# A change to a kernel

A Trainium2 kernel in Tile for eight cores. Each change is traced through the code before it is run; then its result is given, and at the end why.

## The inputs

From the reference program:

~~~python
D_MODEL = 1024
BATCH = 1
SEQ = 256
DEPTH = 2
HEAD_DIM = 64
N_BRANCH = 4
BRANCH_WIDTH = D_MODEL // N_BRANCH
N_META = 16
BLOCK = 128
N_FRONT_PAD = BLOCK - N_META
SB_HEADS = BRANCH_WIDTH // HEAD_DIM
GLA_HEADS = BRANCH_WIDTH // HEAD_DIM
GLA_DK = HEAD_DIM // 2
GLA_DV = HEAD_DIM
GLA_LOW_RANK = 16
GLA_GATE_NORMALIZER = 16.0
ML_HEADS = BRANCH_WIDTH // HEAD_DIM
ML_DH = HEAD_DIM
CONV_WIDTH = 4
RET_HEADS = BRANCH_WIDTH // HEAD_DIM
RET_DH = HEAD_DIM
D_FF = -(-8 * D_MODEL // (3 * 256)) * 256
ROPE_BASE = 10000.0
NORM_EPS = 1e-6
IN_SPLIT_SIZES = (
    BRANCH_WIDTH, BRANCH_WIDTH, BRANCH_WIDTH,
    GLA_HEADS * GLA_DK, GLA_HEADS * GLA_DK, GLA_HEADS * GLA_DV,
    GLA_HEADS * GLA_DV, GLA_LOW_RANK,
    2 * BRANCH_WIDTH, BRANCH_WIDTH, ML_HEADS, ML_HEADS, BRANCH_WIDTH,
    BRANCH_WIDTH, BRANCH_WIDTH, BRANCH_WIDTH, BRANCH_WIDTH,
    N_BRANCH * D_MODEL,
)
IN_WIDTH = sum(IN_SPLIT_SIZES)
kernel_name = "hybrid_sb_gla_mlstm_retnet_block"
def setup_float32(seed: int = 0) -> dict:
    key = jax.random.key(0)
    ks = jax.random.split(key, 24)
    def nrm(k, shape, scale):
        return jax.random.normal(k, shape, F32) * scale
    def gain(k, shape):
        return 1.0 + 0.02 * jax.random.normal(k, shape, F32)
    return {
        'x': nrm(ks[0], (BATCH, SEQ, D_MODEL), 1.0),
        'meta_tokens': nrm(ks[1], (N_META, D_MODEL), 1.0),
        'norm_mix_pre': gain(ks[2], (DEPTH, D_MODEL)),
        'norm_mix_post': gain(ks[3], (DEPTH, D_MODEL)),
        'norm_ffn_pre': gain(ks[4], (DEPTH, D_MODEL)),
        'norm_ffn_post': gain(ks[5], (DEPTH, D_MODEL)),
        'w_in': nrm(ks[6], (DEPTH, D_MODEL, IN_WIDTH), D_MODEL ** -0.5),
        'gla_w_gate_up': nrm(ks[7], (DEPTH, GLA_LOW_RANK, GLA_HEADS * GLA_DK), GLA_LOW_RANK ** -0.5),
        'gla_b_gate': nrm(ks[8], (DEPTH, GLA_HEADS * GLA_DK), 0.1),
        'gla_norm': gain(ks[9], (DEPTH, GLA_HEADS * GLA_DV)),
        'ml_conv': nrm(ks[10], (DEPTH, CONV_WIDTH, 2 * BRANCH_WIDTH), CONV_WIDTH ** -0.5),
        'ml_b_i': nrm(ks[11], (DEPTH, ML_HEADS), 0.1),
        'ml_b_f': jnp.linspace(3.0, 6.0, ML_HEADS, dtype=F32)[None, :] + nrm(ks[12], (DEPTH, ML_HEADS), 0.1),
        'ml_norm': gain(ks[13], (DEPTH, BRANCH_WIDTH)),
        'ret_norm': gain(ks[14], (DEPTH, BRANCH_WIDTH)),
        'w_branch': nrm(ks[15], (DEPTH, N_BRANCH, BRANCH_WIDTH, D_MODEL), BRANCH_WIDTH ** -0.5),
        'b_merge': nrm(ks[16], (DEPTH, N_BRANCH, D_MODEL), 0.1),
        'w_out': nrm(ks[17], (DEPTH, D_MODEL, D_MODEL), D_MODEL ** -0.5),
        'ffn_w_gate': nrm(ks[18], (DEPTH, D_MODEL, D_FF), D_MODEL ** -0.5),
        'ffn_w_up': nrm(ks[19], (DEPTH, D_MODEL, D_FF), D_MODEL ** -0.5),
        'ffn_w_down': nrm(ks[20], (DEPTH, D_FF, D_MODEL), D_FF ** -0.5),
    }
def setup_float32(seed=0):
    import zlib
    import numpy as np
    out = dict(_drawn_inputs(seed))
    spreads = {}
    factors = {'norm_ffn_post': 2.962,
     'gla_norm': 16.744,
     'ml_b_i': 64.0,
     'ml_norm': 18.404,
     'ret_norm': 18.164}
    for name, (base, spread) in spreads.items():
        noise = np.random.default_rng([zlib.crc32(name.encode()), seed]).standard_normal(out[name].shape)
        drawn = base * np.exp(spread * noise) if base else spread * noise
        out[name] = __import__('jax').numpy.asarray(drawn.astype(out[name].dtype))
    for name, factor in factors.items():
        out[name] = (out[name] * factor).astype(out[name].dtype)
    return out
def setup_inputs():
    return {k: jnp.asarray(v).astype(jnp.bfloat16) for k, v in setup_float32(0).items()}
~~~

## The kernel

This version passes the check below. Parts that the changes do not touch are left out, as marked.

~~~python
import contextlib
import numpy as np
import ml_dtypes
from concourse import mybir
import concourse.bass as bass
BF = mybir.dt.bfloat16
F32 = mybir.dt.float32
A = mybir.ActivationFunctionType
O = mybir.AluOpType
ALL = ("core_a", "core_b", "hbm")
L = 2
GR = [slice(0, 3), slice(3, 6), slice(6, 8)]
T = 272
Q = 136
KCOLS = [(0, 136), (60, 136), (120, 136)]
SOFF = [0, 136, 212]
KSZ = [128, 128, 16]
NS = 228
NEG = -30000.0
C_ID, C_SA, C_SB, C_NU, C_MS, C_MI, C_II, C_P01, C_BD = 0, 128, 162, 196, 324, 552, 780, 908, 1136
C_W = 1264
CB_N = 1329
F_D, F_R = 0, 228
CF_N = 636
def _consts():
    cb = np.zeros((8, 128, CB_N), np.float32)
    cf = np.zeros((8, 128, CF_N), np.float32)
    j = np.arange(Q)
    k = np.arange(128)
    for c in range(8):
        h, half = c // 2, c % 2
        pos = j + 68 if half else np.where(j < 68, j, j + 136)
        gam = np.log1p(-np.exp2(-5.0 - h))
        cb[c, :, C_ID:C_ID + 128] = np.eye(128)
        cb[c, :, C_NU:C_NU + 128] = -(k[:, None] >= k[None, :]).astype(np.float32)
        for b in range(3):
            lo, hi = KCOLS[b]
            kp = (128 * b + k)[:, None]
            qp = pos[None, lo:hi]
            real = kp < T
            s = slice(SOFF[b], SOFF[b] + hi - lo)
            strict = (kp < qp) & real
            incl = (kp <= qp) & real
            cb[c, :, C_MS:C_MS + NS][:, s] = np.where(strict, 0, NEG)
            cb[c, :, C_MI:C_MI + NS][:, s] = np.where(incl, 0, NEG)
            cb[c, :, C_P01:C_P01 + NS][:, s] = incl
            cf[c, :, F_D:F_D + NS][:, s] = np.where(incl, np.exp(gam * np.maximum(qp - kp, 0)), 0) * 0.125
        own0 = 1.0 if c == 0 else 0.0
        cb[c, :34, C_SA:C_SA + 34] = np.eye(34) * own0
        cb[c, :34, C_SB:C_SB + 34] = np.eye(34) * (1 - own0)
        cb[c, :, C_II:C_II + 128] = np.where(k[:, None] < 64, k[:, None] == k[None, :] % 64, (k[:, None] - 32) % 64 == k[None, :] % 64)
        cb[c, :, C_BD:C_BD + 128] = (k[:, None] // 64 == k[None, :] // 64) / 64.0
        inv = 10000.0 ** (-np.arange(32) / 32.0)
        p = np.concatenate([np.arange(T), pos])
        ang = inv[:, None] * p[None, :]
        cs, sn = np.cos(ang), np.sin(ang)
        cf[c, :, F_R:F_R + 272] = np.concatenate([cs, cs, sn, -sn], 0)[:, :272]
        cf[c, :, F_R + 272:F_R + 408] = np.concatenate([cs, cs, -sn, sn], 0)[:, 272:]
        cb[c, 52 + h, C_W + 32] = 1.0
        cb[c, 48 + h, C_W + 64] = 1.0
    return cb.astype(ml_dtypes.bfloat16), cf
def input_shard_spec():
    return {
        "w_branch": (None, None, None, ALL),
        "b_merge": (None, None, ALL),
        "ffn_w_gate": (None, None, ALL),
        "ffn_w_up": (None, None, ALL),
        "ffn_w_down": (None, ALL, None),
    }
def kernel(tc, ins, outs):
    nc = tc.nc
    v, s, g, pe, sy = nc.vector, nc.scalar, nc.gpsimd, nc.tensor, nc.sync
    act = s.activation
    cbh, cfh = _consts()
    cbd = nc.inline_tensor(cbh, name="cb_tab")
    cfd = nc.inline_tensor(cfh, name="cf_tab")
    pid = nc.partition_id()
    h = pid // 2
    half = pid % 2
    why = "follows from the core index, which is 0 to 7"
    xoff = nc.s_assert_within(pid * 34 - ((pid + 7) // 8) * 16, 0, 222, skip_runtime_bounds_check_because=why)
    q0 = nc.s_assert_within(half * 68, 0, 68, skip_runtime_bounds_check_because=why)
    q1 = nc.s_assert_within(204 - q0, 136, 204, skip_runtime_bounds_check_because=why)
    G = [list(range(8))]
    W = 1056
    with tc.sbuf_pool(name="cst", bufs=1) as cp, tc.sbuf_pool(name="wk", bufs=1) as wk, \
            tc.psum_pool(name="ps", bufs=1) as pp:
        def ps(tag, bufs, dt=F32, n=512):
            return pp.tile([128, n], dt, tag=tag, bufs=bufs, name=tag)
        CB = cp.tile([128, CB_N], BF, name="CB")
        CF = cp.tile([128, CF_N], F32, name="CF")
        xa = cp.tile([34, 1024], BF, name="xa")
        xb = cp.tile([34, 1024], BF, name="xb")
        PA = cp.tile([16, 128], BF, name="PA")
        PT = cp.tile([80, 128], BF, name="PT")
        PC = cp.tile([128, 96], F32, name="PC")
        x, meta = ins["x"], ins["meta_tokens"]
        cb0 = cbd[:][bass.ds(pid, 1)].rearrange("o p f -> (o p) f")
        s.dma_start(out=xa[0:16], in_=meta[:, :])
        s.dma_start(out=xb[:], in_=x[0, bass.ds(xoff, 34), :])
        sy.dma_start(out=CB[:, 0:C_NU], in_=cb0[:, 0:C_NU])
        s.preload_act_table_set("natural_log_exp_and_others")
        sy.dma_start(out=xa[16:34], in_=x[0, 0:18, :])
        sy.dma_start(out=PA[:], in_=ins["norm_mix_pre"][:, :].rearrange("l (k c) -> (l k) c", c=128))
        g.memset(PT[:], 0.0)
        def gate_load(l):
            sy.dma_start(out=Wxs[l][48:56, :], in_=cb0[48:56, C_W:C_W + 65])
            sy.dma_start(out=Wxs[l][32:48, 0:32], in_=ins["gla_w_gate_up"][l, :, bass.ds(h * 32, 32)])
        def load_params():
            for i, nm in enumerate(["norm_mix_post", "norm_ffn_pre", "norm_ffn_post"]):
                sy.dma_start(out=PT[16 * i:16 * i + 16], in_=ins[nm][:, :].rearrange("l (k c) -> (l k) c", c=128))
            sy.dma_start(out=PT[48:56], in_=ins["b_merge"][:, :, :].rearrange("l n c -> (l n) c"))
        def load_params2():
            mc = ins["ml_conv"][:, :, :].rearrange("l j c -> (l j) c")
            g.dma_start(out=PT[56:64, 0:64], in_=mc[:, bass.ds(h * 64, 64)])
            g.dma_start(out=PT[56:64, 64:128], in_=mc[:, bass.ds(h * 64 + 256, 64)])
            g.dma_start(out=PT[68:70, 0:32], in_=ins["gla_b_gate"][:, bass.ds(h * 32, 32)])
            g.dma_start(out=PT[68:70, 32:33], in_=ins["ml_b_f"][:, bass.ds(h, 1)])
            g.dma_start(out=PT[68:70, 64:65], in_=ins["ml_b_i"][:, bass.ds(h, 1)])
            g.dma_start(out=PT[64:66, 0:64], in_=ins["gla_norm"][:, bass.ds(h * 64, 64)])
            g.dma_start(out=PT[64:66, 64:128], in_=ins["ml_norm"][:, bass.ds(h * 64, 64)])
            g.dma_start(out=PT[66:68, 0:64], in_=ins["ret_norm"][:, bass.ds(h * 64, 64)])
        win = ins["w_in"]
        wA, wM, wB, wO, wG, wU, wD = ([] for _ in range(7))
        Wxs = [cp.tile([64, 65], BF, name=f"Wx{l}") for l in range(L)]
        for l in range(L):
            wA.append(cp.tile([128, 8, W], BF, name=f"wA{l}"))
            wM.append(cp.tile([128, 8, 4, 128], BF, name=f"wM{l}"))
            wB.append(cp.tile([128, 2, 4, 128], BF, name=f"wB{l}"))
            wO.append([cp.tile([128, 8, 512], BF, name=f"wO{i}", tag=f"wO{i}", bufs=1) for i in range(2)])
            wG.append(cp.tile([128, 8, 352], BF, name=f"wG{l}"))
            wU.append(cp.tile([128, 8, 352], BF, name=f"wU{l}"))
            wD.append(cp.tile([128, 3, 1024], BF, name=f"wD{l}"))
        def attn_loads(l):
            w = wA[l]
            def ld(dst, n, src):
                sy.dma_start(out=w[:, :, dst:dst + n], in_=win[l, :, src].rearrange("(k p) c -> p k c", p=128))
            def hd(base, n=64):
                return bass.ds(h * n + base, n)
            out = [lambda a=a: ld(*a) for a in [
                (64, 64, hd(256)), (0, 32, hd(896, 32)), (32, 16, slice(1536, 1552)), (48, 8, slice(2320, 2328)),
                (256, 64, hd(1552)), (320, 64, hd(1808)), (576, 64, hd(0)), (512, 64, hd(3352)),
                (128, 64, hd(2840)), (640, 64, hd(2584)), (192, 32, hd(768, 32)), (384, 64, hd(1280)), (448, 64, hd(2328)),
                (800, 64, hd(512)), (864, 64, hd(1024)), (928, 64, hd(2064)), (992, 64, hd(3096))]]
            return out
        def merge_load(l, n):
            sy.dma_start(out=wM[l][:, :, n, :], in_=win[l, :, bass.ds(pid * 128 + 3608 + n * 1024, 128)].rearrange("(k p) c -> p k c", p=128))
        def branch_load(l):
            wb = ins["w_branch"]
            for n, (base, blk) in enumerate([(64, 1), (0, 0), (64, 0), (0, 1)]):
                sy.dma_start(out=wB[l][base:base + 64, blk], in_=wb[l, n].rearrange("(h d) c -> d h c", d=64))
        def out_load(l, i, parts=(0, 4), n=4):
            for k0 in parts:
                sy.dma_start(out=wO[l][i][:, k0:k0 + n], in_=ins["w_out"][l, k0 * 128:(k0 + n) * 128, i * 512:(i + 1) * 512].rearrange("(k p) c -> p k c", p=128))
        def ffn_load(l):
            for wt, nm in ((wG, "ffn_w_gate"), (wU, "ffn_w_up")):
                for k0 in (0, 4):
                    sy.dma_start(out=wt[l][:, k0:k0 + 4], in_=ins[nm][l, k0 * 128:(k0 + 4) * 128].rearrange("(k p) c -> p k c", p=128))
        def down_load(l):
            sy.dma_start(out=wD[l][:, 0:2], in_=ins["ffn_w_down"][l, 0:256].rearrange("(k p) c -> p k c", p=128))
            sy.dma_start(out=wD[l][0:96, 2], in_=ins["ffn_w_down"][l, 256:352])
        ones = cp.tile([128, 128], BF, name="ones")
        v.memset(ones[:], 1.0)
        onew = cp.tile([128, 256], BF, name="onew")
        v.memset(onew[:], 1.0)
        for l in range(L):
            v.memset(Wxs[l][32:64, :], 0.0)
            v.memset(wA[l][:, :, 56:64], 0.0)
        load_params2()
        la = attn_loads(0)
        cfc = cfd[:][bass.ds(pid, 1)].rearrange("o p f -> (o p) f")
        for i in range(8):
            la[i]()
            if i == 5:
                gate_load(0)
                load_params()
        sy.dma_start(out=CB[:, C_NU:C_P01], in_=cb0[:, C_NU:C_P01])
        for i in (8, 9, 10):
            la[i]()
        sy.dma_start(out=CF[:, F_R:CF_N], in_=cfc[:, F_R:CF_N])
        for i in (13, 14, 15, 16, 11, 12):
            la[i]()
        sy.dma_start(out=CB[:, C_P01:C_W], in_=cb0[:, C_P01:C_W])
        sy.dma_start(out=CF[:, 0:F_R], in_=cfc[:, 0:F_R])
        for n in (3, 2, 1, 0):
            merge_load(0, n)
        branch_load(0)
        out_load(0, 0, (0, 2, 4), 2)
        ident = CB[:, C_ID:C_ID + 128]
        negU = CB[:, C_NU:C_NU + 128]
        ms = CB[:, C_MS:C_MS + NS]
        mi = CB[:, C_MI:C_MI + NS]
        p01 = CB[:, C_P01:C_P01 + NS].bitcast(mybir.dt.int16)
        II = CB[:, C_II:C_II + 128]
        BD = CB[:, C_BD:C_BD + 128]
        Dret = CF[:, F_D:F_D + NS]
        RT = CF[:, F_R:F_R + 408]
        negones = cp.tile([128, 128], BF, name="negones")
        v.memset(negones[:], -1.0)
        onesm = cp.tile([128, 128], BF, name="onesm")
        v.memset(onesm[:], 1.0 / 1024)
        eps = cp.tile([128, 1], F32, name="eps")
        v.memset(eps[:], 1e-6)
        sbk = cp.tile([128, 384], BF, name="sbk")
        glk = cp.tile([32, 384], BF, name="glk")
        mlk = cp.tile([64, 384 + Q], BF, name="mlk")
        rtk = cp.tile([128, 384], BF, name="rtk")
        DK = cp.tile([65, 384], F32, name="DK")
        DQ = cp.tile([65, Q], F32, name="DQ")
        xr = cp.tile([128, 275], BF, name="xr")
        for t in (sbk, glk, rtk):
            v.memset(t[:, 272:384], 0.0)
        v.memset(mlk[:, 272:384], 0.0)
        v.memset(xr[:, 0:3], 0.0)
        v.memset(DK[:], 0.0)
        v.memset(DQ[:], 0.0)
        v.memset(DK[32:33, :], 1.0)
        v.memset(DQ[64:65, :], 1.0)
        Wcs = [cp.tile([128, 4, 128], BF, name=f"Wc{l}") for l in range(L)]
        identf = cp.tile([128, 128], F32, name="identf")
        g.tensor_copy(identf[:], ident)
        pgl = cp.tile([128, NS], BF, name="pgl")
        v.memset(pgl[:], 0.0)
        D2 = cp.tile([128, Q], F32, name="D2")
        v.memset(D2[:], 1.0)
        hn = [[cp.tile([128, 4, 272], BF, name=f"hn{l}{i}") for i in range(2)] for l in range(L)]
        fT = [[cp.tile([128, 4, 272], BF, name=f"fT{l}{i}") for i in range(2)] for l in range(L)]
        ya = [[cp.tile([128, 8, Q], BF, name=f"ya{l}{i}") for i in range(2)] for l in range(L)]
        ma = [cp.tile([128, 8, 34], BF, name=f"ma{l}") for l in range(L)]
        pa = [[cp.tile([128, 8, (c.stop - c.start) * 34], BF, name=f"pa{l}{i}") for i, c in enumerate(GR)] for l in range(L)]
        shared = [t[:] for t in hn[0] + hn[1] + fT[0] + fT[1] + ya[0] + ya[1] + ma + pa[0]]
        def warm(n, tag=("gt", 1)):
            t = ps(*tag)
            for _ in range(n):
                pe.matmul(t[:, 0:256], lhsT=ones[:], rhs=onew[:], start=True, stop=True)
        def col(i):
            return PC[:, i:i + 1]
        def gain(i, l):
            return PC[:, i * 16 + 8 * l:i * 16 + 8 * l + 8].unsqueeze(2).to_broadcast([128, 8, 34])
        with contextlib.ExitStack() as stk:
            stk.enter_context(tc.manual_schedule(engines={mybir.EngineType.PE, mybir.EngineType.SP}))
            cc = stk.enter_context(tc.collective(replica_groups=G, shared_outs=shared, sems=17))
            sems = list(cc.sems)
            def xchg(dst, src, **kw):
                sem = sems.pop(0)
                inc = cc.remote_dma_broadcast_einops(dst, src, remote_sem=sem, **kw)
                return sem, inc, dst
            def arrive(x3):
                cc.wait_inc(x3[0], x3[1], acquire=[x3[2]])
            hT = cp.tile([128, 8, 34], F32, name="hT")
# ... lines 251 to 254 left out
            for k in range(8):
                pe.matmul(hv[:, k, :], lhsT=xa[:, k * 128:(k + 1) * 128], rhs=CB[0:34, C_SA:C_SA + 34], start=True, stop=False)
                pe.matmul(hv[:, k, :], lhsT=xb[:, k * 128:(k + 1) * 128], rhs=CB[0:34, C_SB:C_SB + 34], start=False, stop=True)
            v.tensor_copy(hT[:], hv)
            pe.transpose(pt_ps[:, 0:16], PA[:, :], ident[0:16, 0:16])
            v.tensor_copy(PC[:, 0:16], pt_ps[:, 0:16])
            mhe = wk.tile([128, 34], F32, name="mhe")
            hg = wk.tile([128, 8, 34], F32, name="hg")
            def over_k(ap):
                return ap.unsqueeze(1).to_broadcast([128, 8, 34])
            def mean_mm(out, src):
                for k in range(8):
                    pe.matmul(out, lhsT=onesm[:], rhs=src[:, k], start=(k == 0), stop=(k == 7))
            def send(src, r, dst):
                x3s = []
                for i in range(2):
                    hb = wk.tile([128, 4, 34], BF, name=f"hb{i}")
                    v.tensor_tensor(hb[:], src[:, 4 * i:4 * i + 4], over_k(r)[:, 4 * i:4 * i + 4], O.mult)
                    x3 = xchg(dst[i][:].rearrange("p k (r f) -> p k r f", r=8), hb[:], repeat="R p k f -> S p k R f")
                    x3s.append((x3[0], x3[1], dst[i][:]))
                return x3s
            def mark(dst, src):
                g.tensor_copy(dst, src)
            def two_norms(parts, gi, l, gj, lj, dst):
                AE = mybir.EngineType
                two = tc.manual_schedule(engines={AE.PE, AE.DVE, AE.Activation, AE.Pool, AE.SP})
                two.__enter__()
                sq = wk.tile([128, 8, 34], BF, name="sq")
                pg = wk.tile([128, 8, 34], F32, name="pg")
                pgg = wk.tile([128, 8, 34], F32, name="pgg")
                cd = wk.tile([128, 8, 2, 34], BF, name="cd")
                hs2 = wk.tile([128, 8, 34], F32, name="hs2")
                se, u, xx, lt, r1 = (wk.tile([128, 34], F32, name=nm) for nm in ("se", "u", "xx", "lt", "r1"))
# ... lines 288 to 305 left out
                for k in range(8):
                    pe.matmul(m2v, lhsT=onesm[:], rhs=cd[:, k], start=(k == 0), stop=(k == 7))
                act(lt[:], mp[:, 0:34], A.Ln, bias=eps[:])
                act(se[:], lt[:], A.Exp, scale=0.5)
                v.scalar_tensor_tensor(u[:], mp[:, 0:34], 1e-6, mhe[:], O.add, O.mult)
                v.tensor_tensor(hs2[:], hg[:], over_k(se[:]), O.mult)
# ... lines 312 to 314 left out
                v.tensor_scalar(xx[:], xx[:], 1e-30, None, O.max)
                act(u[:], xx[:], A.Ln)
                act(u[:], u[:], A.Exp, scale=-0.5)
                for i in (0, 4):
                    v.tensor_tensor(hs2[:, i:i + 4], hs2[:, i:i + 4], pgg[:, i:i + 4], O.add)
                x3s = send(hs2, u[:], dst)
                act(r1[:], lt[:], A.Exp, scale=-0.5)
                act(lt[:], lt[:], A.Exp, scale=-1.0)
                v.tensor_tensor(pg[:], pg[:], over_k(r1[:]), O.mult)
                v.tensor_tensor(hT[:], hT[:], pg[:], O.add)
# ... lines 325 to 331 left out
            sq = wk.tile([128, 8, 34], BF, name="sq")
# ... lines 333 to 335 left out
            r0_ = wk.tile([128, 34], F32, name="r1")
            act(r0_[:], mp[:, 0:34], A.Ln, bias=eps[:])
            act(r0_[:], r0_[:], A.Exp, scale=-0.5)
            v.tensor_scalar(mhe[:], mp[:, 0:34], 1e-6, None, O.add)
            warm(13)
            for x3 in send(hg, r0_[:], hn[0]):
                arrive(x3)
            for l in range(L):
                w = wA[l]
                H = hn[l]
                Wx, Wc = Wxs[l], Wcs[l]
                bias = PC[:, 84 + l:85 + l]
                hq = wk.tile([128, 8, Q], BF, name="hq")
                for i in range(2):
                    v.tensor_copy(hq[:, 4 * i:4 * i + 4, 0:68], H[i][:, :, bass.ds(q0, 68)])
                    v.tensor_copy(hq[:, 4 * i:4 * i + 4, 68:136], H[i][:, :, bass.ds(q1, 68)])
                def projA(c0, n=128, t=None, ks=range(8)):
                    if t is None:
                        t = ps("pj", 3)
                    for k in ks:
                        pe.matmul(t[0:n, 0:272], lhsT=w[:, k, c0:c0 + n], rhs=H[k // 4][:, k % 4, :], start=(k == 0), stop=(k == 7))
                    return t
                def projB(t, o0, c0, n=128):
                    for k in range(8):
                        pe.matmul(t[0:n, o0:o0 + Q], lhsT=w[:, k, c0:c0 + n], rhs=hq[:, k, :], start=(k == 0), stop=(k == 7))
                def scores(t, kt, qt, base, n, first=True, last=True):
                    for b in range(3):
                        lo, hi = KCOLS[b]
                        pe.matmul(t[:, SOFF[b]:SOFF[b] + hi - lo], lhsT=kt[base:base + n, b * 128:(b + 1) * 128],
                                  rhs=qt[:, lo:hi], start=first, stop=(b == 2) if last is None else last)
                def pv(out, vt, c0, p):
                    for b in range(3):
                        lo, hi = KCOLS[b]
                        pe.matmul(out[:, lo:hi], lhsT=vt[0:KSZ[b], b, c0:c0 + 64],
                                  rhs=p[0:KSZ[b], SOFF[b]:SOFF[b] + hi - lo], start=(b == 0), stop=(b == 2))
                V = wk.tile([128, 3, 256], BF, name="V")
                def projV(b):
                    vp = ps("pj", 3)
                    n = KSZ[b]
                    for k in range(8):
                        pe.matmul(vp[0:n, 0:256], lhsT=H[k // 4][:, k % 4, 128 * b:128 * b + n], rhs=w[:, k, 800:1056], start=(k == 0), stop=(k == 7))
                    if b != 1:
                        act(V[0:n, b, :], vp[0:n, 0:256], A.Copy)
                    else:
                        v.tensor_copy(V[0:n, b, :], vp[0:n, 0:256])
                mg = wk.tile([128, 4, 272], F32, name="mg", bufs=1)
                def merge_mm(n, t=None, ks=range(8)):
                    if t is None:
                        t = ps("pj", 3)
                    for k in ks:
                        pe.matmul(t[:, 0:272], lhsT=wM[l][:, k, n, :], rhs=H[k // 4][:, k % 4, :], start=(k == 0), stop=(k == 7))
                    return t
                def merge_gate(n, t):
                    act(mg[:, n, :], t[:, 0:272], A.Sigmoid, bias=col(64 + 4 * l + n))
                g.tensor_copy(w[:, :, 704:736], w[:, :, 672:704])
                g.tensor_copy(w[:, :, 736:768], w[:, :, 640:672])
                AE = mybir.EngineType
                att = tc.manual_schedule(engines={AE.PE, AE.DVE, AE.Activation, AE.SP})
                att.__enter__()
                a1 = projA(0, ks=range(4))
                a3 = projA(256, ks=range(4))
                projA(0, t=a1, ks=range(4, 8))
                projA(256, t=a3, ks=range(4, 8))
                ch = wk.tile([64, 272], BF, name="ch")
                cl = wk.tile([64, 272], BF, name="cl")
                gk = wk.tile([32, 272], F32, name="gk")
                sbq = wk.tile([128, Q], BF, name="sbq")
                act(ch[32:56, :], a1[32:56, 0:272], A.Copy)
                act(xr[:, 3:275], a3[:, 0:272], A.Copy)
                if l:
                    gp = ps("gt", 1)
                    projB(gp, Q, 512)
                    act(sbq[64:128, :], gp[64:128, Q:2 * Q], A.Copy, scale=0.125)
                v.tensor_tensor(cl[32:56, :], a1[32:56, 0:272], ch[32:56, :], O.subtract)
                if l == 0:
                    pt2 = ps("po", 2, BF, 1024)
                    pe.transpose(pt2[:, 0:80], PT[:, :], ident[0:80, 0:80])
                    v.tensor_copy(PC[:, 16:96], pt2[:, 0:80])
                    g.tensor_tensor(hg[:], hT[:], gain(2, 0), O.mult)
                    for ll in range(L):
                        for j in range(4):
                            (v if ll == 0 else g).tensor_scalar(Wcs[ll][:, j, :], ident, col(72 + 4 * ll + j), None, O.mult)
                if l:
                    v.tensor_copy(sbk[64:128, 0:272], a1[64:128, 0:272])
                    v.tensor_copy(gk[:], a1[0:32, 0:272])
                else:
                    warm(2)
                gg = ps("po", 2)
                pe.matmul(gg[0:65, 0:272], lhsT=Wx[32:56, 0:65], rhs=ch[32:56, :], start=True, stop=False)
                pe.matmul(gg[0:65, 0:272], lhsT=Wx[32:56, 0:65], rhs=cl[32:56, :], start=False, stop=True)
                if l == 0:
                    warm(1)
                    gp = ps("gt", 1)
                    projB(gp, Q, 512)
                    act(sbq[64:128, :], gp[64:128, Q:2 * Q], A.Copy, scale=0.125)
                    v.tensor_copy(sbk[64:128, 0:272], a1[64:128, 0:272])
                    v.tensor_copy(gk[:], a1[0:32, 0:272])
                cv = ps("po", 2)
                for j in range(4):
                    pe.matmul(cv[:, 0:272], lhsT=Wc[:, j, :], rhs=xr[:, j:j + 272], start=(j == 0), stop=(j == 3))
                ssb = ps("sc", 2)
                pe.matmul(ssb[:, 0:NS], lhsT=ident, rhs=ms, start=True, stop=False)
                scores(ssb, sbk, sbq[64:128, :], 64, 64, False, None)
                ga = wk.tile([33, 272], F32, name="ga")
                act(ga[:], gg[0:33, 0:272], A.Abs, bias=bias[0:33])
                act(ga[:], ga[:], A.Exp, scale=-1.0)
                act(ga[:], ga[:], A.Ln, bias=1.0)
                gm = wk.tile([33, 272], F32, name="gm")
                v.tensor_scalar(gm[:], gg[0:33, 0:272], bias[0:33], 0.0, O.add, O.min)
                ct = wk.tile([128, 272], F32, name="ct")
                v.tensor_scalar(ct[:], cv[:, 0:272], -40.0, None, O.max)
                na = wk.tile([128, NS], F32, name="na")
                act(na[:], ssb[:, 0:NS], A.Abs)
                act(na[:], na[:], A.Exp, scale=-1.0)
                act(na[:], na[:], A.Ln, bias=1.0)
                act(ct[:], ct[:], A.Exp, scale=-1.0)
                act(ct[:], ct[:], A.Ln, bias=1.0)
                act(ct[:], ct[:], A.Exp, scale=-1.0)
                cum = wk.tile([33, 272], F32, name="cum")
                mr = wk.tile([64, 2, 272], F32, name="mr")
                mq = wk.tile([64, Q], F32, name="mq")
                cb2 = wk.tile([32, 2], F32, name="cb2")
                cq = wk.tile([32, Q], F32, name="cq")
                sp = wk.tile([128, NS], BF, name="sp")
                v.tensor_tensor_scan(cum[:], gm[:], ga[:], 0.0, O.add, O.subtract)
                v.scalar_tensor_tensor(DK[64:65, 0:272], gg[64:65, 0:272], bias[64:65], cum[32:33, :], O.add, O.subtract)
                v.scalar_tensor_tensor(sp[:], ssb[:, 0:NS], 0.0, na[:], O.max, O.add)
                v.tensor_tensor_scan(mr[32:33, 0, :], DK[64:65, 0:272], DK[64:65, 0:272], -1e30, O.max, O.max)
                g.tensor_scalar(cb2[:, 0:1], cum[0:32, 135:136], 1.0 / 16, None, O.mult)
                g.tensor_scalar(cb2[:, 1:2], cum[0:32, 135:136], -1.0 / 16, None, O.mult)
                for o, qq in ((0, q0), (68, q1)):
                    g.tensor_copy(cq[:, o:o + 68], cum[0:32, bass.ds(qq, 68)])
                for o, qq in ((0, q0), (68, q1)):
                    v.tensor_scalar(DQ[32:33, o:o + 68], mr[32:33, 0, bass.ds(qq, 68)], -1.0, None, O.mult)
                g.tensor_tensor(mr[32:33, 1, :], mr[32:33, 0, :], cum[32:33, :], O.add)
                for o, qq in ((0, q0), (68, q1)):
                    g.tensor_scalar(mq[32:33, o:o + 68], mr[32:33, 1, bass.ds(qq, 68)], -1.0, 40.0, O.mult, O.min)
                a2 = projA(128, 96)
                rq = ps("pj", 3)
                projB(rq, 0, 640)
                v.tensor_tensor(mlk[:, 0:272], cv[64:128, 0:272], ct[64:128, :], O.mult)
                for o, qq in ((0, q0), (68, q1)):
                    v.tensor_tensor(mlk[:, 384 + o:452 + o], cv[0:64, bass.ds(qq, 68)], ct[0:64, bass.ds(qq, 68)], O.mult)
                zk = wk.tile([128, 272], BF, name="zk")
                v.tensor_tensor(zk[0:64, :], a2[0:64, 0:272], RT[0:64, 0:272], O.mult)
                v.tensor_tensor(zk[64:128, :], a2[0:64, 0:272], RT[64:128, 0:272], O.mult)
                zq = wk.tile([128, Q], BF, name="zq")
                v.tensor_tensor(zq[:], rq[:, 0:Q], RT[:, 272:408], O.mult)
                gc = wk.tile([128, 2, Q], F32, name="gc")
                gc2 = gc[:].rearrange("p a b -> p (a b)")
                def branch_gates():
                    v.tensor_scalar(gc2, gp[:, 0:2 * Q], -40.0, None, O.max)
                    act(gc2, gc2, A.Exp, scale=-1.0)
                    act(gc2, gc2, A.Ln, bias=1.0)
                    act(gc2, gc2, A.Exp, scale=-1.0)
                if l:
                    projB(gp, 0, 384)
                for b in range(3):
                    lo, hi = KCOLS[b]
                    pe.matmul(ssb[:, SOFF[b]:SOFF[b] + hi - lo], lhsT=negU[0:KSZ[b], :],
                              rhs=sp[0:KSZ[b], SOFF[b]:SOFF[b] + hi - lo], start=False, stop=False, skip_group_check=True)
                    for b2 in range(b + 1, 3):
                        l2, h2 = KCOLS[b2]
                        pe.matmul(ssb[:, SOFF[b] + l2 - lo:SOFF[b] + h2 - lo], lhsT=negones[0:KSZ[b2], :],
                                  rhs=sp[0:KSZ[b2], SOFF[b2]:SOFF[b2] + h2 - l2], start=False, stop=False, skip_group_check=True)
                asb = wk.tile([128, NS], BF, name="asb")
                act(asb[:], ssb[:, 0:NS], A.Exp)
                kf = wk.tile([32, 272], F32, name="kf")
                act(kf[:], cum[0:32, :], A.Exp, scale=-1.0 / 16, bias=cb2[:, 0:1])
                act(cq[:], cq[:], A.Exp, scale=1.0 / 16, bias=cb2[:, 1:2])
                if l:
                    projV(0)
                else:
                    warm(3, ("pj", 3))
                dml = ps("sc", 2)
                pe.matmul(dml[:, 0:NS], lhsT=ident, rhs=mi, start=True, stop=False)
                for b in range(3):
                    lo, hi = KCOLS[b]
                    pe.matmul(dml[:, SOFF[b]:SOFF[b] + hi - lo], lhsT=DK[:, b * 128:(b + 1) * 128], rhs=DQ[:, lo:hi], start=False, stop=(b == 2))
                sml = ps("sc", 2)
                scores(sml, mlk, mlk[:, 384:384 + Q], 0, 64)
                kr = ps("po", 2)
                pe.matmul(kr[:, 0:272], lhsT=II, rhs=zk[:], start=True, stop=True)
                wml = wk.tile([128, NS], F32, name="wml")
                act(wml[:], dml[:, 0:NS], A.Exp)
                act(rtk[:, 0:272], kr[:, 0:272], A.Copy)
                glq = wk.tile([32, Q], BF, name="glq")
                v.tensor_tensor(glk[:, 0:272], gk[:], kf[:], O.mult)
                for o, qq in ((0, q0), (68, q1)):
                    v.scalar_tensor_tensor(glq[:, o:o + 68], a2[64:96, bass.ds(qq, 68)], 32.0 ** -0.5, cq[:, o:o + 68], O.mult, O.mult)
                pml = wk.tile([128, NS], BF, name="pml")
                v.scalar_tensor_tensor(pml[:], sml[:, 0:NS], 0.125, wml[:], O.mult, O.mult)
                if l:
                    branch_gates()
# ... lines 530 to 533 left out
                scores(sgl, glk, glq[:], 0, 32)
                v.copy_predicated(pgl[:], p01, sgl[:, 0:NS])
                srt = ps("sc", 2)
                scores(srt, rtk, zq[:], 0, 128)
                prt = wk.tile([128, NS], BF, name="prt")
                if l == 0:
                    projB(gp, 0, 384)
                v.tensor_tensor(prt[:], srt[:, 0:NS], Dret, O.mult)
                if l == 0:
                    branch_gates()
# ... lines 544 to 547 left out
                fl = wk.tile([128, Q], F32, name="fl")
                act(fl[64:128, :], pf[64:128, 0:Q], A.Exp, scale=2.0)
                gn0, gn1 = col(80 + l), col(82 + l)
                v.scalar_tensor_tensor(gc[0:64, 0, :], gp[0:64, 0:Q], gn0[0:64], gc[0:64, 0, :], O.mult, O.mult)
                v.tensor_scalar(gc[64:128, 0, :], gc[64:128, 0, :], gn0[64:128], None, O.mult)
                v.scalar_tensor_tensor(gc[0:64, 1, :], gp[0:64, Q:2 * Q], gn1[0:64], gc[0:64, 1, :], O.mult, O.mult)
                projV(2)
                t3 = merge_mm(3, None, range(3))
                ys = wk.tile([128, 2, Q], BF, name="ys")
                hs = wk.tile([128, 2, Q], BF, name="hs")
                hr = wk.tile([128, 2, Q], F32, name="hr")
                ad = wk.tile([128, Q], F32, name="ad")
# ... lines 560 to 577 left out
                v.scalar_tensor_tensor(hr[:, 0, :], D2[:], 1e-6, hp[:, 0:Q], O.mult, O.add)
                act(hr[:, 0, :], hr[:, 0, :], A.Ln)
                hp1 = ps("pj", 3)
                pe.matmul(hp1[0:64, 0:Q], lhsT=BD[0:64, 0:64], rhs=hs[0:64, 1, :], start=True, stop=True)
                v.tensor_tensor(gc[:, 0, :], gc[:, 0, :], pm[:, 0:Q], O.mult)
                act(hr[:, 0, :], hr[:, 0, :], A.Exp, scale=-0.5)
                act(hr[0:64, 1, :], hp1[0:64, 0:Q], A.Ln, bias=eps[0:64])
                act(hr[0:64, 1, :], hr[0:64, 1, :], A.Exp, scale=-0.5)
                v.tensor_tensor(gc[0:64, 1, :], gc[0:64, 1, :], pr[0:64, 0:Q], O.mult)
                x3s = [None, None]
# ... lines 588 to 605 left out
                prods = wk.tile([128, 4, 272], BF, name="prods", bufs=1)
# ... lines 607 to 625 left out
                mb = wk.tile([128, 8, 34], BF, name="mb")
                mbf = mb[:].rearrange("p a b -> p (a b)")
                for c in (slice(0, 136), slice(136, 272)):
                    v.tensor_tensor(prods[:, 3, c], ts[1][:, c], mg[:, 0, c], O.mult)
                    pe.matmul(msum[c.start // 136][:, 0:136], lhsT=ident, rhs=prods[:, 3, c], start=False, stop=True, skip_group_check=True)
                act(mbf[:, 0:136], msum[0][:, 0:136], A.Copy)
                v.tensor_copy(mbf[:, 136:272], msum[1][:, 0:136])
                arrive(xchg(ma[l][:], mb[:], rearrange="R p S f -> S p R f"))
# ... lines 634 to 636 left out
                def in_groups(ts):
                    return [t[:, 0:(c.stop - c.start) * 34].rearrange("p (k f) -> p k f", f=34) for t, c in zip(ts, GR)]
# ... lines 639 to 651 left out
                if l == L - 1:
                    stk.close()
                    stk.enter_context(tc.manual_schedule(engines={mybir.EngineType.PE, mybir.EngineType.SP}))
                    fin = [cp.tile([128, 8, 512], BF, name=f"fin{i}", tag=f"wO{i}", bufs=1)[0:34, :, 0:384] for i in range(2)]
                    fin.append(wA[0][0:34, :, 0:256])
                    cc = stk.enter_context(tc.collective(replica_groups=G, shared_outs=[t[:] for t in pa[l]] + fin, sems=6))
                    sems.extend(cc.sems)
                hid = wk.tile([128, 3, 272], BF, name="hid")
                r0 = 16 if l == L - 1 else 0
                rs = slice(r0, 272)
                ft = wk.tile([128, 3, 272], F32, name="ft", bufs=1)
                tgs = [ps("pj", 3) for _ in range(3)]
                def gate_mm(m, ks):
                    n = 128 if m < 2 else 96
                    for k in ks:
                        pe.matmul(tgs[m][0:n, rs], lhsT=wG[l][:, k, m * 128:m * 128 + n], rhs=fT[l][k // 4][:, k % 4, rs], start=(k == 0), stop=(k == 7))
                for m, ks in ((0, range(4)), (1, range(4)), (0, range(4, 8)), (1, range(4, 8)), (2, range(8))):
                    gate_mm(m, ks)
                for m in range(3):
# ... lines 671 to 673 left out
                    v.tensor_scalar(f, tg[0:n, rs], -40.0, None, O.max)
                    act(f, f, A.Exp, scale=-1.0)
                    act(f, f, A.Ln, bias=1.0)
                    act(f, f, A.Exp, scale=-1.0)
                    v.tensor_tensor(f, tg[0:n, rs], f, O.mult)
                for m in range(3):
# ... lines 680 to 684 left out
                pb = [wk.tile([128, 8, c.stop - c.start, 34], BF, name=f"pb{i}", bufs=1) for i, c in enumerate(GR)]
# ... lines 686 to 690 left out
                def down(t, c, m):
                    n = 128 if m < 2 else 96
                    pe.matmul(t[:, rs], lhsT=wD[l][0:n, m, c * 128:(c + 1) * 128], rhs=hid[0:n, m, rs], start=(m == 0), stop=(m == 2))
# ... lines 694 to 699 left out
                for c in range(8):
# ... lines 701 to 712 left out
                    for dst, sr in cps:
                        if c % 2:
                            act(dst, sr, A.Copy)
                        else:
                            v.tensor_copy(dst, sr)
                    if c in (2, 5, 7):
                        px.append(xchg(pa[l][i][:], pb[i][:].rearrange("p s k f -> p s (k f)"), rearrange="R p S f -> S p R f"))
                if l == L - 1:
                    hrow = wk.tile([128, 4, 272], F32, name="mg", bufs=1)[0:34].rearrange("p a b -> p (a b)")
# ... lines 722 to 750 left out
            sq = wk.tile([128, 8, 34], BF, name="sq")
            og = wk.tile([128, 8, 34], BF, name="og")
# ... lines 753 to 761 left out
            rr = wk.tile([34, 1], F32, name="rr")
            act(rr[:], mp[0:34, 0:1], A.Ln, bias=eps[0:34])
            act(rr[:], rr[:], A.Exp, scale=-0.5)
            orow = wk.tile([128, 4, 272], BF, name="prods", bufs=1)[0:34].rearrange("p a b -> p (a b)")
            fx = []
# ... lines 767 to 776 left out
        for i, (a, b) in enumerate(cuts):
            e = (sy, s, sy)[i]
            e.dma_start(out=o[0, 18:256, a:b].rearrange("(r i) c -> i r c", r=7), in_=fin[i][:, 1:8, :])
            e.dma_start(out=o[0, 0:18, a:b], in_=fin[i][16:34, 0, :])
~~~

## The check

Each version is built for the chip and then run in the instruction-level simulator with its race detector on. The run must end, and the outputs must be finite and agree with the reference within bounds. A version can fail by a data race, a semaphore race, a deadlock, NaN or inf, wrong values, a read of memory that it has not written, or a refusal by the build. The simulator fills memory that was never written with NaN and refuses most reads of bytes that still belong to an earlier tile. Tile gives a tile its slot at its first write; tiles of one tag take their slots in the order in which the code first writes them, while other ready work may be reordered; a deadlock over slots is found when the kernel is built.

## Change 1, to the kernel above

~~~diff
--- before.py
+++ after.py
@@ -17,16 +17,17 @@
 KSZ = [128, 128, 16]
 NS = 228
 NEG = -30000.0
-C_ID, C_SA, C_SB, C_NU, C_MS, C_MI, C_II, C_P01, C_BD = 0, 128, 162, 196, 324, 552, 780, 908, 1136
-C_W = 1264
-CB_N = 1329
+C_ID, C_SA, C_SB, C_NU, C_MS, C_MI, C_II, C_BD = 0, 128, 162, 196, 324, 552, 780, 908
+C_W = 1036
+CB_N = 1101
 F_D, F_R = 0, 228
-CF_N = 636
+CF_N = 500
 def _consts():
     cb = np.zeros((8, 128, CB_N), np.float32)
     cf = np.zeros((8, 128, CF_N), np.float32)
     j = np.arange(Q)
     k = np.arange(128)
+    mj = np.where(k < 64, k, (k - 32) % 64)
     for c in range(8):
         h, half = c // 2, c % 2
         pos = j + 68 if half else np.where(j < 68, j, j + 136)
@@ -43,19 +44,16 @@
             incl = (kp <= qp) & real
             cb[c, :, C_MS:C_MS + NS][:, s] = np.where(strict, 0, NEG)
             cb[c, :, C_MI:C_MI + NS][:, s] = np.where(incl, 0, NEG)
-            cb[c, :, C_P01:C_P01 + NS][:, s] = incl
             cf[c, :, F_D:F_D + NS][:, s] = np.where(incl, np.exp(gam * np.maximum(qp - kp, 0)), 0) * 0.125
         own0 = 1.0 if c == 0 else 0.0
         cb[c, :34, C_SA:C_SA + 34] = np.eye(34) * own0
         cb[c, :34, C_SB:C_SB + 34] = np.eye(34) * (1 - own0)
-        cb[c, :, C_II:C_II + 128] = np.where(k[:, None] < 64, k[:, None] == k[None, :] % 64, (k[:, None] - 32) % 64 == k[None, :] % 64)
+        cb[c, :, C_II:C_II + 128] = np.where(k[:, None] < 64, k[:, None] == mj[None, :], (k[:, None] - 32) % 64 == mj[None, :])
         cb[c, :, C_BD:C_BD + 128] = (k[:, None] // 64 == k[None, :] // 64) / 64.0
         inv = 10000.0 ** (-np.arange(32) / 32.0)
-        p = np.concatenate([np.arange(T), pos])
-        ang = inv[:, None] * p[None, :]
+        ang = inv[:, None] * np.arange(T)[None, :]
         cs, sn = np.cos(ang), np.sin(ang)
-        cf[c, :, F_R:F_R + 272] = np.concatenate([cs, cs, sn, -sn], 0)[:, :272]
-        cf[c, :, F_R + 272:F_R + 408] = np.concatenate([cs, cs, -sn, sn], 0)[:, 272:]
+        cf[c, :, F_R:F_R + 272] = np.concatenate([cs, cs, sn, -sn], 0)
         cb[c, 52 + h, C_W + 32] = 1.0
         cb[c, 48 + h, C_W + 64] = 1.0
     return cb.astype(ml_dtypes.bfloat16), cf
@@ -101,7 +99,7 @@
         sy.dma_start(out=CB[:, 0:C_NU], in_=cb0[:, 0:C_NU])
         s.preload_act_table_set("natural_log_exp_and_others")
         sy.dma_start(out=xa[16:34], in_=x[0, 0:18, :])
-        sy.dma_start(out=PA[:], in_=ins["norm_mix_pre"][:, :].rearrange("l (k c) -> (l k) c", c=128))
+        s.dma_start(out=PA[:], in_=ins["norm_mix_pre"][:, :].rearrange("l (k c) -> (l k) c", c=128))
         g.memset(PT[:], 0.0)
         def gate_load(l):
             sy.dma_start(out=Wxs[l][48:56, :], in_=cb0[48:56, C_W:C_W + 65])
@@ -174,13 +172,12 @@
             if i == 5:
                 gate_load(0)
                 load_params()
-        sy.dma_start(out=CB[:, C_NU:C_P01], in_=cb0[:, C_NU:C_P01])
+        sy.dma_start(out=CB[:, C_NU:C_W], in_=cb0[:, C_NU:C_W])
         for i in (8, 9, 10):
             la[i]()
         sy.dma_start(out=CF[:, F_R:CF_N], in_=cfc[:, F_R:CF_N])
         for i in (13, 14, 15, 16, 11, 12):
             la[i]()
-        sy.dma_start(out=CB[:, C_P01:C_W], in_=cb0[:, C_P01:C_W])
         sy.dma_start(out=CF[:, 0:F_R], in_=cfc[:, 0:F_R])
         for n in (3, 2, 1, 0):
             merge_load(0, n)
@@ -190,11 +187,12 @@
         negU = CB[:, C_NU:C_NU + 128]
         ms = CB[:, C_MS:C_MS + NS]
         mi = CB[:, C_MI:C_MI + NS]
-        p01 = CB[:, C_P01:C_P01 + NS].bitcast(mybir.dt.int16)
+        p01t = cp.tile([128, NS], BF, name="p01t")
+        p01 = p01t[:].bitcast(mybir.dt.int16)
         II = CB[:, C_II:C_II + 128]
         BD = CB[:, C_BD:C_BD + 128]
         Dret = CF[:, F_D:F_D + NS]
-        RT = CF[:, F_R:F_R + 408]
+        RT = CF[:, F_R:F_R + 272]
         negones = cp.tile([128, 128], BF, name="negones")
         v.memset(negones[:], -1.0)
         onesm = cp.tile([128, 128], BF, name="onesm")
@@ -387,8 +385,7 @@
                     return t
                 def merge_gate(n, t):
                     act(mg[:, n, :], t[:, 0:272], A.Sigmoid, bias=col(64 + 4 * l + n))
-                g.tensor_copy(w[:, :, 704:736], w[:, :, 672:704])
-                g.tensor_copy(w[:, :, 736:768], w[:, :, 640:672])
+                g.tensor_copy(w[:, :, 704:768], w[:, :, 640:704])
                 AE = mybir.EngineType
                 att = tc.manual_schedule(engines={AE.PE, AE.DVE, AE.Activation, AE.SP})
                 att.__enter__()
@@ -412,6 +409,7 @@
                     pe.transpose(pt2[:, 0:80], PT[:, :], ident[0:80, 0:80])
                     v.tensor_copy(PC[:, 16:96], pt2[:, 0:80])
                     g.tensor_tensor(hg[:], hT[:], gain(2, 0), O.mult)
+                    g.tensor_scalar(p01t[:], mi, -1.0, None, O.is_ge)
                     for ll in range(L):
                         for j in range(4):
                             (v if ll == 0 else g).tensor_scalar(Wcs[ll][:, j, :], ident, col(72 + 4 * ll + j), None, O.mult)
@@ -423,6 +421,10 @@
                 gg = ps("po", 2)
                 pe.matmul(gg[0:65, 0:272], lhsT=Wx[32:56, 0:65], rhs=ch[32:56, :], start=True, stop=False)
                 pe.matmul(gg[0:65, 0:272], lhsT=Wx[32:56, 0:65], rhs=cl[32:56, :], start=False, stop=True)
+                ga = wk.tile([33, 272], F32, name="ga")
+                act(ga[:], gg[0:33, 0:272], A.Abs, bias=bias[0:33])
+                act(ga[:], ga[:], A.Exp, scale=-1.0)
+                act(ga[:], ga[:], A.Ln, bias=1.0)
                 if l == 0:
                     warm(1)
                     gp = ps("gt", 1)
@@ -436,10 +438,6 @@
                 ssb = ps("sc", 2)
                 pe.matmul(ssb[:, 0:NS], lhsT=ident, rhs=ms, start=True, stop=False)
                 scores(ssb, sbk, sbq[64:128, :], 64, 64, False, None)
-                ga = wk.tile([33, 272], F32, name="ga")
-                act(ga[:], gg[0:33, 0:272], A.Abs, bias=bias[0:33])
-                act(ga[:], ga[:], A.Exp, scale=-1.0)
-                act(ga[:], ga[:], A.Ln, bias=1.0)
                 gm = wk.tile([33, 272], F32, name="gm")
                 v.tensor_scalar(gm[:], gg[0:33, 0:272], bias[0:33], 0.0, O.add, O.min)
                 ct = wk.tile([128, 272], F32, name="ct")
@@ -480,7 +478,8 @@
                 v.tensor_tensor(zk[0:64, :], a2[0:64, 0:272], RT[0:64, 0:272], O.mult)
                 v.tensor_tensor(zk[64:128, :], a2[0:64, 0:272], RT[64:128, 0:272], O.mult)
                 zq = wk.tile([128, Q], BF, name="zq")
-                v.tensor_tensor(zq[:], rq[:, 0:Q], RT[:, 272:408], O.mult)
+                for o, qq in ((0, q0), (68, q1)):
+                    v.tensor_tensor(zq[:, o:o + 68], rq[:, o:o + 68], RT[:, bass.ds(qq, 68)], O.mult)
                 gc = wk.tile([128, 2, Q], F32, name="gc")
                 gc2 = gc[:].rearrange("p a b -> p (a b)")
                 def branch_gates():
~~~

### Trace

1. The diff in order.
- Table layout: `C_P01` goes, `C_BD` = 908, `C_W` = 1036, `CB_N` = 1101, `CF_N` = 500. A new host array `mj` appears.
- `_consts`: the 0/1 mask is no longer stored; `C_II` uses `mj` for its column index; the rotary table keeps only 272 columns, `[cs, cs, sn, -sn]`.
- The `PA` load moves from the SP queue to the ACT queue.
- The two DMAs of `CB[:, C_NU:C_P01]` and `CB[:, C_P01:C_W]` become one, `C_NU:C_W`.
- New tile `p01t` [128, 228] BF in `cp`; `p01` is its int16 view; `RT` is 272 wide.
- Two half copies in `wA` become one straight copy 640:704 → 704:768.
- GpSimd writes `p01t` from `mi` with `is_ge` when `l == 0`.
- The three `ga` activations move up to just after the `gg` matmuls.
- `zq` is formed in two 68-column pieces with a runtime offset into `RT`.

2. Column arithmetic. `C_II` = 780, and 780 + 128 = 908 = `C_BD`; 908 + 128 = 1036 = `C_W`; `C_W` + 65 = 1101 = `CB_N`. The entries `C_W + 32` and `C_W + 64` lie inside. `gate_load` reads `cb0[48:56, C_W:C_W + 65]` from the DRAM table, up to column 1101. For CF, 228 + 272 = 500. The loads cover `CB` 0:196 and 196:1036, and `CF` 228:500 and 0:228. Every sliced view (`negU`, `ms`, `mi`, `II`, `BD`, `Dret`, `RT`) lies in a loaded range. `BD`, formerly in the late load, now arrives with the earlier one.

3. Does the new rotary algebra still hold? On the key side, `zk` rows are k1·cs, k2·cs, k1·sn, −k2·sn, since `a2[0:64]` is multiplied by both halves of `RT`. The matmul gives row m = Σ over p of `II[p, m]`·`zk[p]`. For p < 64 the test is p == mj[m]; for p in 64..95, (p − 32) % 64 is 32..63; for p in 96..127 it is 0..31. So row m holds krot[mj[m]], with krot = (k1·cs − k2·sn, k2·cs + k1·sn). `mj` is m for m < 64, 32..63 for m in 64..95, and 0..31 for m in 96..127.

4. On the query side the old weights in 704:768 were swapped halves; they are now a straight copy. `projB(rq, 0, 640)` then yields q1, q2, q1, q2 in four 32-row blocks. Multiplied by `[cs, cs, sn, -sn]`, `zq` is q1·cs, q2·cs, q1·sn, −q2·sn. Against `rtk`, rows 64..95 pair q1·sn with krot[32..63], and rows 96..127 pair −q2·sn with krot[0..31]. The total is (q1·cs − q2·sn)·krot_lo + (q2·cs + q1·sn)·krot_hi, which is the rotated product. Had only one of `II` and the weight copy changed, the values would be wrong; the two changes match.

5. Positions of `zq`. Old `pos` for half 0 is j for j < 68, else j + 136, that is 0..67 and 204..271. Now q0 = 0 and q1 = 204, the same. For half 1, `pos` = 68..203; q0 = 68 covers 68..135 and q1 = 136 covers 136..203. The largest end is 204 + 68 = 272, the width of `RT`. Output and `rq` pieces are 0:68 and 68:136, together Q. One input is PSUM and one SBUF, so the limit of one PSUM tensor input on VectorE, as the Trainium skill's PSUM page states it, is kept. fp32 offsets are multiples of 4 bytes. `rq` is complete before the first piece, as Tile orders it after the eight matmuls; both pieces precede `scores(srt, rtk, zq[:], ...)`.

6. `p01t`. Who writes it, and with what? `mi` is 0 where `incl` holds and −30000 elsewhere; slices 0:136, 136:212, 212:228 fill all 228 columns. `is_ge` against −1.0 gives 1.0 or 0.0, in BF patterns 0x3F80 and 0. The old table held the same two patterns, so the int16 predicate is unchanged. The BF rounding of −30000 does not matter to the test. Source and output are SBUF, so GpSimd's inability to reach PSUM is not involved.

7. Is `p01t` ordered? The write comes in the code at `l == 0`, ahead of `v.copy_predicated(pgl[:], p01, sgl[:, 0:NS])`, on a tracked tile; the view shares its bytes, so the VectorE read waits on the Pool write. The `mi` load was queued on SP long before and does not depend on Pool. For `l == 1` the tile is still live and is not rewritten. `cp` has no other tile of tag `p01t`. No cycle arises: the Pool instruction needs only a DMA.

8. Straight copy in `w`. Source 640:704 is written by the `(640, 64, hd(2584))` load, item 9, and destination 704:768 is disjoint from it. The ranges are read together by `projB(rq, 0, 640)`, which Tile orders behind the copy. One Pool instruction replaces two, with partitions kept in place, so no Q7 core reads another's output.

9. `PA` on ACT. ACT is a hardware-DGE issuer, so the plain load is legal there. Its reader is `pe.transpose(pt_ps[:, 0:16], PA[:, :], ...)`, which waits on the DMA through the tile. The two ACT loads before it, `xa[0:16]` and `xb`, wait on nothing from it.

10. Earlier `ga`. Its input `gg` is finished by the two matmuls immediately above. Its bias `PC[:, 84 + l]` lies in `PC[:, 16:96]`, copied from `pt2` at `l == 0` above this point. Could the ACT order now block? At `l == 0` ACT runs `ch`, `xr`, `ga` ×3, then `sbq`. `ga` needs `gg`, which needs `ch`, `cl` and `Wx`; `cl` is a VectorE op after `ch`. None of these needs `sbq`. PE meets the `gg` matmuls before `projB(gp, ...)`, so PE does not wait on ACT for `gg`. At `l == 1` `sbq` already stands ahead, and `projB` for it precedes `gg` on PE.

11. Slots around the move. Tag `po` has two slots: `pt2`, `gg`, then `cv` at `l == 0`; `cv` waits for the `pt2` reader, not for `gg`. `gg` stays live for `gm` and `DK`, which are unmoved. `ga` at `l == 1` overwrites the single slot after the `l == 0` scan, far earlier on VectorE. ACT and VectorE reads of the `gg` bank are serialised by Tile's same-bank tracking.

12. Space: per partition `CB` loses 228·2 = 456 bytes, `CF` loses 136·4 = 544, and `p01t` adds 456 before padding. The total does not grow materially.

13. The left-out lines hold the `rtk`-independent parts and do not bear on these edits. The riskiest new access is the runtime slice of `RT`, closed by `q1` ≤ 204 and 204 + 68 = 272; the riskiest value is the permutation, closed by `mj` matching the unswapped weights. No fault was found, so the forecast is a pass; the residual doubt is `is_ge` on GpSimd, about which the Trainium skill does not say anything.

Verdict before the run: it passes the check (chance of passing: 93 in 100).

### Result

The version passed the check.

## Why change 1 passed

A near version read memory that it had not written, or went out of bounds:

~~~text
concourse.bass_interp.WorkerFailure: Worker process crashed during simulation: 1 (exit code 1), 2 (exit code 1), 3 (exit code 1), 4 (exit code 1), 5 (exit code 1), 6 (exit code 1), 7 (exit code 1), 8 (exit code 1)
Worker 1 raised RuntimeError: Attempt to read data for sbuf tensor sbq_359 (id: 82) accessed memory that's uninitialized
(The other workers' errors are in this exception's `raised`, and on stderr.)
~~~

From that version to this one:

~~~diff
--- before.py
+++ after.py
@@ -422,8 +422,13 @@
                 pe.matmul(gg[0:65, 0:272], lhsT=Wx[32:56, 0:65], rhs=ch[32:56, :], start=True, stop=False)
                 pe.matmul(gg[0:65, 0:272], lhsT=Wx[32:56, 0:65], rhs=cl[32:56, :], start=False, stop=True)
+                ga = wk.tile([33, 272], F32, name="ga")
+                act(ga[:], gg[0:33, 0:272], A.Abs, bias=bias[0:33])
+                act(ga[:], ga[:], A.Exp, scale=-1.0)
+                act(ga[:], ga[:], A.Ln, bias=1.0)
                 if l == 0:
                     warm(1)
                     gp = ps("gt", 1)
                     projB(gp, Q, 512)
+                    act(sbq[64:128, :], gp[64:128, Q:2 * Q], A.Copy, scale=0.125)
                     v.tensor_copy(sbk[64:128, 0:272], a1[64:128, 0:272])
                     v.tensor_copy(gk[:], a1[0:32, 0:272])
@@ -434,10 +439,4 @@
                 pe.matmul(ssb[:, 0:NS], lhsT=ident, rhs=ms, start=True, stop=False)
                 scores(ssb, sbk, sbq[64:128, :], 64, 64, False, None)
-                ga = wk.tile([33, 272], F32, name="ga")
-                act(ga[:], gg[0:33, 0:272], A.Abs, bias=bias[0:33])
-                act(ga[:], ga[:], A.Exp, scale=-1.0)
-                act(ga[:], ga[:], A.Ln, bias=1.0)
-                if l == 0:
-                    act(sbq[64:128, :], gp[64:128, Q:2 * Q], A.Copy, scale=0.125)
                 gm = wk.tile([33, 272], F32, name="gm")
                 v.tensor_scalar(gm[:], gg[0:33, 0:272], bias[0:33], 0.0, O.add, O.min)
~~~

The place most easily broken is the `l == 0` order around `sbq`. The scores matmul `scores(ssb, sbk, sbq[64:128, :], 64, 64, False, None)` reads `sbq`, and at `l == 0` its only writer is `act(sbq[64:128, :], gp[64:128, Q:2 * Q], A.Copy, scale=0.125)`. In this version that line stands directly after `projB(gp, Q, 512)`, above `scores`, so the read is traced behind a write.

The near version had the same activation after `scores`, beside the `ga` lines. There the first trip reads `sbq` before any write exists in program order, so no wait can be derived. Its message fits: `sbq_359` "accessed memory that's uninitialized". The rule comes from the message and the code: a read is ordered only behind writes that precede it in the code.

The `ga` move alone is harmless: `gg` is complete after its two matmuls, and none of its inputs needs `sbq`.

The other risk, the rotary rewrite, holds because `mj` in `C_II` permutes the keys to match the straight copy `w[:, :, 704:768]`, and the runtime slices of `RT` end at 204 + 68 = 272.

The trace in hindsight. The forecast was right. Steps 3 to 5 decided the values, step 10 the ACT order: it lists `ga` before `sbq` and finds that `ga` does not need it, though it never states that the `sbq` write still precedes `scores`. Step 2's 908, 1036, 1101 and 500 recount correctly, as does step 5's 272. Step 13 says the left-out lines "hold the `rtk`-independent parts"; that is a guess about unprinted lines and does not fit the code, since `prt`, which is formed from `rtk`, has no reader in the printed lines. The forecast leaned on its second half, that those lines "do not bear on these edits", without seeing them. Step 10's clause that PE "does not wait on ACT for `gg`" is false as worded: the `gg` matmuls read `ch`, which ACT writes, as the same step says; what holds is that they do not wait on `ga` or, at `l == 0`, on `sbq`. The pass settles the doubt about `is_ge` on GpSimd for build and simulator only; a chip was not run.

To carry over. When activations are moved around a block that runs only on one trip of the layer loop, check for each trip that every tile read by a following matmul has its write earlier in the code.
